# Gated linear and stick-breaking attention layer with product-key expert feed-forward

A Trainium2 kernel in raw Bass, and a series of changes to it. Each change is traced through the code, then its result is given.

The kernel projects the inputs, runs gated linear attention in chunks of 64 and stick-breaking attention in blocks of 128, then mixes, adds the residual and normalises into `x_sb`. A feed-forward phase follows: for each of four blocks and eight heads the vector engine picks 16 experts, the Pool queue gathers their rows into an eight-slot ring `rows`, and the engines process them in groups of four. Per group the vector engine forms `dots`, the scalar engine applies Gelu, `weigh` multiplies by the gates, `diagonals` builds scaled identity tiles, and `values` accumulates them against the rows into two PSUM banks per block. Routing for the next block is interleaved with the current block's groups. Each engine runs its own program, and counting semaphores such as `landed`, `gelu_done`, `w_done`, `diag_done` and `v_done` order them.

## The inputs

The reference program's inputs, by name, type and shape:

~~~text
x: float32 [1, 512, 1024]
w_in: float32 [1, 1024, 3088]
w_gla_gate: float32 [1, 16, 256]
b_gla_gate: float32 [1, 256]
gla_norm_g: float32 [1, 4, 128]
sb_norm_g: float32 [1, 8, 64]
w_out: float32 [1, 1024, 1024]
ln1_g: float32 [1, 1024]
ln1_b: float32 [1, 1024]
peer_w_query: float32 [1, 1024, 2048]
peer_sub_keys: float32 [1, 8, 2, 128, 128]
peer_u: float32 [1, 16384, 1024]
peer_v: float32 [1, 16384, 1024]
ln2_g: float32 [1, 1024]
ln2_b: float32 [1, 1024]
~~~

## The kernel

This version passes the check below.

~~~python
from contextlib import ExitStack
import concourse.bass as bass
from concourse import mybir
F32 = mybir.dt.float32
U32 = mybir.dt.uint32
ALU = mybir.AluOpType
ACT = mybir.ActivationFunctionType
AX_X = mybir.AxisListType.X
P = 128
D = 1024
SEQ = 512
NB = SEQ // P
KC = D // P
GH, GDK, GDV, GC = 4, 64, 128, 64
RANK = 16
GATE_TEMP = 16.0
SH, SD = 8, 64
PH, NKEYS, TOPK = 8, 128, 16
QW = 2 * P
SLOTS = PH * TOPK
ALPHA = 2.0 ** 0.25
EPS = 1e-5
LOWEST = -3.0e38
RING = 8
GROUP = 4
GROUPS = TOPK // GROUP
C_QK, C_VG, C_GG, C_A, C_QS, C_KS, C_VS = 0, 512, 1024, 1536, 1552, 2064, 2576
W_GROUPS = [C_QK, C_VG, C_GG, C_QS, C_KS, C_VS]
WBUFS = 3
class Steps:
    def __init__(self, eng, sem):
        self.eng, self.sem, self.n = eng, sem, 0
    def __call__(self, ins):
        self.n += 1
        ins.then_inc(self.sem, 1)
    def wait(self):
        self.eng.wait_ge(self.sem, self.n)
    def restart(self):
        if self.n:
            self.wait()
        self.eng.sem_clear(self.sem)
        self.n = 0
def hybrid_layer(nc, x, xT, w_in, w_gate, b_gate, gains, w_out, ln, w_query, keysT, experts, out):
    ctx = ExitStack()
    with ctx:
        def sb(name, shape, dt=F32):
            return ctx.enter_context(nc.sbuf_tensor(name, shape, dt))
        def sem(name):
            return ctx.enter_context(nc.semaphore(name))
        bank = [ctx.enter_context(nc.psum_tensor(f"bank{i}", [P, 512], F32)) for i in range(8)]
        x_sb = sb("x_sb", [P, NB, D])
        x1T = sb("x1T", [P, KC, P])
        ln_sb = sb("ln_sb", [P, 4, D])
        gains_sb = sb("gains_sb", [P, D])
        ring = sb("ring", [P, RING * 2 * D])
        big = sb("big", [P, KC * PH * QW])
        keys = sb("keys", [P, 2 * PH * NKEYS])
        scr = sb("scr", [P, 6144])
        ident = sb("ident", [P, P])
        neg_tri = sb("neg_tri", [P, P])
        neg_one = sb("neg_one", [P, P])
        before = sb("before", [P, P])
        chunk_mask = sb("chunk_mask", [P, P])
        carry = sb("carry", [P, SEQ])
        iota16 = sb("iota16", [P, TOPK])
        bg_sb = sb("bg_sb", [P, 2])
        stats = sb("stats", [P, 2, 6])
        mv = sb("mv", [P, 2])
        rstd = sb("rstd", [P, 1])
        ms = sb("ms", [P, GH + SH])
        xT_sb = ring[:, 0:KC * SEQ].rearrange("p (k t) -> p k t", k=KC)
        w_buf = [ring[:, (i + 1) * 4096:(i + 2) * 4096].rearrange("p (k n) -> p k n", k=KC)
                 for i in range(WBUFS)]
        wa_sb = scr[:, 4096:4096 + KC * RANK].rearrange("p (k n) -> p k n", k=KC)
        wg_sb = scr[0:RANK, 4096 + KC * RANK:4096 + KC * RANK + 256]
        qgT = big[:, 0:1024].rearrange("p (h t) -> p h t", h=2)
        kgT = big[:, 1024:2048].rearrange("p (h t) -> p h t", h=2)
        qsT = big[:, 2048:4096].rearrange("p (h t) -> p h t", h=4)
        ksT = big[:, 4096:6144].rearrange("p (h t) -> p h t", h=4)
        vg = big[:, 6144:8192].rearrange("p (b n) -> p b n", b=NB)
        gg = big[:, 8192:10240].rearrange("p (b n) -> p b n", b=NB)
        vs = big[:, 10240:12288].rearrange("p (b n) -> p b n", b=NB)
        aT = big[0:RANK, 12288:12800]
        kin = big[:, 12800:13824].rearrange("p (h t) -> p h t", h=2)
        oT = big[:, 13824:14848].rearrange("p (k t) -> p k t", k=KC)
        attm = big[:, 14848:15360].rearrange("p (r h t) -> p r h t", r=2, h=2)
        wo_sb = ring[:, 0:8192].rearrange("p (k n) -> p k n", k=KC)
        wT = ring[:, 8192:12288].rearrange("p (r c n) -> p r c n", r=2, c=NB)
        sp = ring[:, 12288:16384].rearrange("p (r c n) -> p r c n", r=2, c=NB)
        o_n = keys[:, 0:1024]
        kstT = keys[:, 1024:2048].rearrange("p (b h n) -> p b h n", b=NB, h=2)
        cum = scr[:, 0:1024].rearrange("p (h t) -> p h t", h=2)
        ecum = scr[:, 1024:2048].rearrange("p (h t) -> p h t", h=2)
        t1 = scr[:, 2048:3072].rearrange("p (h t) -> p h t", h=2)
        t2 = scr[:, 3072:4096].rearrange("p (h t) -> p h t", h=2)
        state = scr[:, 4096:6144].rearrange("p (c h n) -> p c h n", c=8, h=2)
        lse = scr[:, 0:2048].rearrange("p (c n) -> p c n", c=NB)
        zmin = scr[:, 2048:2560]
        sq = scr[:, 2560:3584]
        egate = scr[:, 3584:4096]
        wq_sb = big[:, :].rearrange("p (k n) -> p k n", k=KC)
        rows = [ring[:, i * 2 * D:(i + 1) * 2 * D] for i in range(RING)]
        q_sb = scr[:, 0:256]
        qT_sb = scr[:, 256:512].rearrange("p (s t) -> p s t", s=2)
        sc = scr[:, 512:768].rearrange("p (s n) -> p s n", s=2)
        sc2 = scr[:, 768:1024].rearrange("p (s n) -> p s n", s=2)
        cand = scr[:, 1024:1280]
        cand2 = scr[:, 1280:1536]
        onehot = scr[:, 1536:2048].rearrange("p (s k a) -> p s k a", s=2, k=TOPK)
        diag = scr[:, 2048:3072].rearrange("p (s n) -> p s n", s=RING)
        gates = scr[:, 3072:3328]
        top = scr[:, 3328:3360].rearrange("p (s k) -> p s k", s=2)
        topf = scr[:, 3360:3392].rearrange("p (s k) -> p s k", s=2)
        posf = scr[:, 3392:3424].rearrange("p (s k) -> p s k", s=2)
        sel = scr[:, 3424:3456].rearrange("p (s k) -> p s k", s=2)
        best = scr[:, 3456:3472]
        eb = scr[:, 3472:3488]
        nbest = scr[:, 3488:3489]
        esum = scr[:, 3489:3490]
        gate_now = scr[:, 3496:3512]
        dots = scr[:, 3512:3520].rearrange("p (s k) -> p s k", s=2)
        acts = scr[:, 3520:3528].rearrange("p (s k) -> p s k", s=2)
        wts = scr[:, 3528:3536].rearrange("p (s k) -> p s k", s=2)
        y2 = scr[:, 4096:5120]
        zeros = scr[:, 5120:5632]
        topi = sb("topi", [P, 2, TOPK], U32)
        pos = sb("pos", [P, 2, TOPK], U32)
        idx = sb("idx", [P, 2 * SLOTS], U32)
        idx_now = sb("idx_now", [P, 2, GROUP], U32)
        xT_in, wa_in, x_in, consts_in, wo_in, wq_in, keys_in = (
            sem(n) for n in ("xT_in", "wa_in", "x_in", "consts_in", "wo_in", "wq_in", "keys_in"))
        w_in_sem = [sem(f"w_in{i}") for i in range(WBUFS)]
        made, filled = sem("made"), sem("filled")
        proj_group, proj_tile, ev_act, ev_dve = (sem(n) for n in ("proj_group", "proj_tile", "ev_act", "ev_dve"))
        act_steps, dve_steps, pool_steps = (sem(n) for n in ("act_steps", "dve_steps", "pool_steps"))
        u_ready, uabs, umin, uexp, cumd, ecumd, kst_exp, dlast, qk_ready, kst_T, kst_copied, su_ready, st_ready = (
            sem(n) for n in ("u_ready", "uabs", "umin", "uexp", "cumd", "ecumd", "kst_exp", "dlast", "qk_ready",
                             "kst_T", "kst_copied", "su_ready", "st_ready"))
        z_ready, l_ready, sp_ready, zc_ready, zmin_ready, w_exp, w_masked, att_ready, attm_ready, av_ready, go_ready = (
            sem(n) for n in ("z_ready", "l_ready", "sp_ready", "zc_ready", "zmin_ready", "w_exp", "w_masked",
                             "att_ready", "attm_ready", "av_ready", "go_ready"))
        o_copied, ms_ready, rs_ready, eg_ready, on_ready, oT_ready, oT_copied, mix_ready, var1, rstd1, x1_ready = (
            sem(n) for n in ("o_copied", "ms_ready", "rs_ready", "eg_ready", "on_ready", "oT_ready", "oT_copied",
                             "mix_ready", "var1", "rstd1", "x1_ready"))
        x1T_done, x1T_copied, q_done, q_copied, qT_done, qT_copied, sc_done, sc_copied, best_ready, gexp, routed = (
            sem(n) for n in ("x1T_done", "x1T_copied", "q_done", "q_copied", "qT_done", "qT_copied", "sc_done",
                             "sc_copied", "best_ready", "gexp", "routed"))
        landed = [sem(f"landed{i}") for i in range(RING)]
        dot_done, gelu_done, w_done, diag_done, v_done, ffn_done, var2, rstd2, y_ready, stored = (
            sem(n) for n in ("dot_done", "gelu_done", "w_done", "diag_done", "v_done", "ffn_done", "var2", "rstd2",
                             "y_ready", "stored"))
        tiles = []
        for g, c in enumerate(W_GROUPS):
            for j in range(4):
                if c == C_QK:
                    tiles.append((g, "w", j, (qgT, kgT)[j // 2][:, j % 2, :], 1.0))
                elif c == C_QS:
                    tiles.append((g, "w", j, qsT[:, j, :], SD ** -0.5))
                elif c == C_KS:
                    tiles.append((g, "w", j, ksT[:, j, :], 1.0))
                else:
                    tiles.append((g, "x", j, {C_VG: vg, C_GG: gg, C_VS: vs}[c][:, j, :], 1.0))
            if g == 0:
                tiles.append((0, "a", 0, aT, 1.0))
        NT = len(tiles)
        block = ctx.enter_context(nc.Block())
        def zi(b, par, c):
            return sum(2 * (i + 1) for i in range(b)) + par * (b + 1) + (b - c)
        ZB = 4
        units = lambda b, h: b * PH + h
        @block.sync
        def _(sp_eng):
            xT_v = xT.rearrange("(k p) t -> p k t", p=P)
            w_v = w_in.rearrange("(k p) n -> p k n", p=P)
            sp_eng.dma_start(xT_sb, xT_v).then_inc(xT_in, 16)
            for g, c in enumerate(W_GROUPS):
                if g >= WBUFS:
                    sp_eng.wait_ge(proj_group, g - WBUFS + 1)
                sp_eng.dma_start(w_buf[g % WBUFS], w_v[:, :, c:c + 512]).then_inc(w_in_sem[g % WBUFS], 16)
                if g == 0:
                    with nc.allow_non_contiguous_dma(reason="16 columns"):
                        sp_eng.dma_start(wa_sb, w_v[:, :, C_A:C_A + RANK]).then_inc(wa_in, 16)
                    sp_eng.dma_start(wg_sb, w_gate).then_inc(wa_in, 16)
                    sp_eng.dma_start(bg_sb[:], b_gate).then_inc(wa_in, 16)
            sp_eng.dma_start(x_sb[:], x.rearrange("(b p) d -> p b d", p=P)).then_inc(x_in, 16)
            sp_eng.dma_start(gains_sb[:], gains.partition_broadcast(P)).then_inc(consts_in, 16)
            for i in range(4):
                sp_eng.dma_start(ln_sb[:, i, :], ln[i:i + 1, :].rearrange("a d -> (a d)").partition_broadcast(P)).then_inc(consts_in, 16)
            sp_eng.wait_ge(proj_group, len(W_GROUPS))
            sp_eng.dma_start(wo_sb, w_out.rearrange("(k p) n -> p k n", p=P)).then_inc(wo_in, 16)
            sp_eng.wait_ge(mix_ready, NB)
            sp_eng.dma_start(keys[:], keysT).then_inc(keys_in, 16)
            sp_eng.dma_start(wq_sb, w_query.rearrange("(k p) n -> p k n", p=P)).then_inc(wq_in, 16)
            out_v = out.rearrange("(b p) d -> b p d", p=P)
            for b in range(NB):
                sp_eng.wait_ge(y_ready, b + 1)
                sp_eng.dma_start(out_v[b], y2).then_inc(stored, 16)
            sp_eng.wait_ge(stored, 16 * NB)
        @block.gpsimd
        def _(pool):
            g = nc.gpsimd
            st = Steps(pool, pool_steps)
            g.memset(ident[:], 0.0)
            g.memset(neg_one[:], -1.0)
            g.memset(neg_tri[:], -1.0)
            g.memset(before[:], 1.0)
            g.memset(chunk_mask[:], 1.0)
            g.memset(carry[:], 1.0)
            st(g.iota(iota16[:], [[1, TOPK]], base=0, channel_multiplier=0, allow_small_or_imprecise_dtypes=True))
            st.wait()
            g.affine_select(out=ident[:], in_=ident[:], compare_op=ALU.not_equal, fill=1.0, base=0,
                            pattern=[[-1, P]], channel_multiplier=1)
            g.affine_select(out=neg_tri[:], in_=neg_tri[:], compare_op=ALU.is_ge, fill=0.0, base=0,
                            pattern=[[-1, P]], channel_multiplier=1)
            g.affine_select(out=before[:], in_=before[:], compare_op=ALU.is_gt, fill=0.0, base=0,
                            pattern=[[1, P]], channel_multiplier=-1)
            g.memset(carry[:, :].rearrange("p (c t) -> p c t", t=GC)[:, :, 0:1], 0.0)
            st(g.affine_select(out=chunk_mask[:], in_=chunk_mask[:], compare_op=ALU.is_ge, fill=0.0, base=0,
                               pattern=[[1, P]], channel_multiplier=-1))
            st.wait()
            g.affine_select(out=chunk_mask[:, GC:P], in_=chunk_mask[:, GC:P], compare_op=ALU.is_ge, fill=0.0, base=-GC,
                            pattern=[[0, GC]], channel_multiplier=1).then_inc(made, 1)
            for b in range(NB):
                st.restart()
                with pool.Fori(0, PH) as h:
                    for grp in range(GROUPS):
                        half = grp % 2
                        if grp == 0:
                            pool.wait_ge(routed, h + (b * PH + 1))
                        pool.wait_ge(v_done, h * GROUPS + (b * PH * GROUPS + grp + 1))
                        st(g.tensor_copy(idx_now[:, half, :], idx[:, bass.ds(h * TOPK + ((b % 2) * SLOTS + grp * GROUP), GROUP)]))
                        st.wait()
                        for k in range(GROUP):
                            s = half * GROUP + k
                            g.indirect_dma_start(rows[s], None, experts, bass.IndirectOffsetOnAxis(
                                ap=idx_now[:, half, k:k + 1], axis=0)).then_inc(landed[s], 16)
                    st.restart()
        @block.tensor
        def _(pe):
            t = nc.tensor
            pe.wait_ge(xT_in, 16)
            for i, (grp, side, j, _, _) in enumerate(tiles):
                if side == "a":
                    pe.wait_ge(wa_in, 48)
                elif j == 0:
                    pe.wait_ge(w_in_sem[grp % WBUFS], 16 * (grp // WBUFS + 1))
                if i >= 8:
                    pe.wait_ge((ev_act, ev_dve)[i % 2], (i - 8) // 2 + 1)
                w = w_buf[grp % WBUFS]
                for k in range(KC):
                    if side == "w":
                        mm = t.matmul(bank[i % 8][:], w[:, k, j * P:(j + 1) * P], xT_sb[:, k, :], start=k == 0, stop=k == KC - 1)
                    elif side == "x":
                        mm = t.matmul(bank[i % 8][:], xT_sb[:, k, j * P:(j + 1) * P], w[:, k, :], start=k == 0, stop=k == KC - 1)
                    else:
                        mm = t.matmul(bank[i % 8][0:RANK, :], wa_sb[:, k, :], xT_sb[:, k, :], start=k == 0, stop=k == KC - 1)
                mm.then_inc(proj_tile, 1)
                if i + 1 == NT or (tiles[i + 1][0] != grp):
                    pe.wait_ge(proj_tile, i + 1)
                    pe.sem_inc(proj_group, 1)
            pe.wait_ge(ev_act, (NT + 1) // 2)
            pe.wait_ge(ev_dve, NT // 2)
            for hp in range(2):
                t.matmul(bank[hp][:], wg_sb[:, hp * P:(hp + 1) * P], aT, start=True, stop=True).then_inc(u_ready, 1)
            pe.wait_ge(qk_ready, 1)
            pe.wait_ge(made, 1)
            for b in range(NB):
                for hp in range(2):
                    i = 2 * b + hp
                    mm = t.transpose(bank[2 + i // 4][:, (i % 4) * P:(i % 4 + 1) * P], kgT[:, hp, b * P:(b + 1) * P], ident[:])
                    if i % 4 == 3:
                        mm.then_inc(kst_T, 1)
            pe.wait_ge(kst_copied, 2)
            for c in range(7):
                if c >= 4:
                    pe.wait_ge(st_ready, c - 3)
                b, r = c // 2, (c % 2) * GC
                for h in range(GH):
                    hp, q = h // 2, (h % 2) * GDK
                    mm = t.matmul(bank[4 + c % 4][q:q + GDK, hp * GDV:(hp + 1) * GDV], kstT[r:r + GC, b, hp, q:q + GDK],
                                  vg[r:r + GC, b, h * GDV:(h + 1) * GDV], start=True, stop=True)
                mm.then_inc(su_ready, 1)
            for b in range(NB):
                for par in range(2):
                    r = par * SD
                    for c in range(b, -1, -1):
                        n = zi(b, par, c)
                        z = bank[n % ZB]
                        if n < ZB:
                            pe.wait_ge(st_ready, 7)
                        else:
                            pe.wait_ge(w_exp, n - ZB + 1)
                        for j in range(4):
                            mm = t.matmul(z[:, j * P:(j + 1) * P], ksT[r:r + SD, j, c * P:(c + 1) * P],
                                          qsT[r:r + SD, j, b * P:(b + 1) * P], start=j == 0, stop=False, skip_group_check=True)
                        mm.then_inc(z_ready, 1)
                    for c in range(b, -1, -1):
                        n = zi(b, par, c)
                        pe.wait_ge(sp_ready, n + 1)
                        for c2 in range(b, c, -1):
                            t.matmul(bank[n % ZB][:], neg_one[:], sp[:, par, c2, :], start=False, stop=False, skip_group_check=True)
                        t.matmul(bank[n % ZB][:], neg_tri[:], sp[:, par, c, :], start=False, stop=True,
                                 skip_group_check=True).then_inc(zc_ready, 1)
                if b:
                    pe.wait_ge(x1_ready, b)
                for h in range(GH):
                    hp, par = h // 2, h % 2
                    q = par * GDK
                    mm = t.matmul(bank[5 + par][:, hp * P:(hp + 1) * P], kin[q:q + GDK, hp, b * P:(b + 1) * P],
                                  qgT[q:q + GDK, hp, b * P:(b + 1) * P], start=True, stop=True)
                mm.then_inc(att_ready, 1)
                pe.wait_ge(w_exp, zi(b, 1, 0) + 1)
                pe.wait_ge(w_masked, 2 * (b + 1))
                for h in range(SH):
                    j, par = h // 2, h % 2
                    for c in range(b + 1):
                        mm = t.matmul(bank[4][:, h * SD:(h + 1) * SD], wT[:, par, c, j * P:(j + 1) * P],
                                      vs[:, c, h * SD:(h + 1) * SD], start=c == 0, stop=c == b)
                mm.then_inc(av_ready, 1)
                pe.wait_ge(attm_ready, b + 1)
                for h in range(GH):
                    hp, par = h // 2, h % 2
                    q, ob = par * GDK, bank[7 if par == 0 else 5]
                    mm = t.matmul(ob[:, hp * GDV:(hp + 1) * GDV], attm[:, par, hp, :], vg[:, b, h * GDV:(h + 1) * GDV],
                                  start=True, stop=False, skip_group_check=True)
                    for r in range(2):
                        c = 2 * b + r
                        if c:
                            mm = t.matmul(ob[r * GC:(r + 1) * GC, hp * GDV:(hp + 1) * GDV],
                                          qgT[q:q + GDK, hp, c * GC:(c + 1) * GC], state[q:q + GDK, c, hp, :],
                                          start=False, stop=True, skip_group_check=True)
                mm.then_inc(go_ready, 1)
                pe.wait_ge(on_ready, b + 1)
                for k in range(KC):
                    mm = t.transpose(bank[6 + k // 4][:, (k % 4) * P:(k % 4 + 1) * P], o_n[:, k * P:(k + 1) * P], ident[:])
                    if k % 4 == 3:
                        mm.then_inc(oT_ready, 1)
                pe.wait_ge(oT_copied, 2 * (b + 1))
                pe.wait_ge(wo_in, 16)
                for n in range(2):
                    for k in range(KC):
                        mm = t.matmul(bank[4 + n][:], oT[:, k, :], wo_sb[:, k, n * 512:(n + 1) * 512], start=k == 0, stop=k == KC - 1)
                mm.then_inc(mix_ready, 1)
            def transpose_x1(b):
                pe.wait_ge(x1_ready, b + 1)
                pe.wait_ge(sc_copied, b * PH + 1)
                for k in range(KC):
                    mm = t.transpose(bank[6 + k // 4][:, (k % 4) * P:(k % 4 + 1) * P], x_sb[:, b, k * P:(k + 1) * P], ident[:])
                mm.then_inc(x1T_done, 1)
                pe.wait_ge(x1T_copied, b + 1)
            def query(h, u0):
                u = h + u0
                for k in range(KC):
                    mm = t.matmul(bank[4][:, 0:QW], x1T[:, k, :], wq_sb[:, k, bass.ds(h * QW, QW)], start=k == 0, stop=k == KC - 1)
                mm.then_inc(q_done, 1)
            def query_T(h, u0):
                pe.wait_ge(q_copied, h + (u0 + 1))
                for s in range(2):
                    mm = t.transpose(bank[5][:, s * P:(s + 1) * P], q_sb[:, s * P:(s + 1) * P], ident[:])
                mm.then_inc(qT_done, 1)
            def scores(h, u0):
                pe.wait_ge(qT_copied, h + (u0 + 1))
                pe.wait_ge(sc_copied, h + (u0 + 1))
                for s in range(2):
                    mm = t.matmul(bank[6][:, s * P:(s + 1) * P], qT_sb[:, s, :], keys[:, bass.ds(h * QW + s * P, P)], start=True, stop=True)
                mm.then_inc(sc_done, 1)
            def values(h, b, grp):
                half = grp % 2
                pe.wait_ge(diag_done, h * GROUPS + (b * PH * GROUPS + grp + 1))
                for k in range(GROUP):
                    s = half * GROUP + k
                    for n in range(2):
                        mm = t.matmul(bank[2 * (b % 2) + n][:], diag[:, s, :], rows[s][:, D + n * 512:D + (n + 1) * 512],
                                      start=False, stop=False, skip_group_check=True)
                mm.then_inc(v_done, 1)
            pe.wait_ge(wq_in, 16)
            pe.wait_ge(keys_in, 16)
            transpose_x1(0)
            with pe.Fori(0, PH) as h:
                query(h, 0)
                query_T(h, 0)
                scores(h, 0)
            pe.wait_ge(filled, 1)
            for b in range(NB):
                if b >= 2:
                    pe.wait_ge(ffn_done, b - 1)
                for n in range(2):
                    mm = t.matmul(bank[2 * (b % 2) + n][:], zeros[:, 0:P], zeros, start=True, stop=False, skip_group_check=True)
                    if b == 0:
                        mm.then_inc(v_done, 1)
                if b < NB - 1:
                    transpose_x1(b + 1)
                with pe.Fori(0, PH) as h:
                    u0 = (b + 1) * PH
                    route = b < NB - 1
                    if route:
                        query(h, u0)
                    values(h, b, 0)
                    if route:
                        query_T(h, u0)
                    values(h, b, 1)
                    if route:
                        scores(h, u0)
                    values(h, b, 2)
                    values(h, b, 3)
        @block.scalar
        def _(act):
            a = nc.scalar
            st = Steps(act, act_steps)
            for i, (_, side, _, dst, scale) in enumerate(tiles):
                if i % 2 == 0:
                    act.wait_ge(proj_tile, i + 1)
                    src = bank[i % 8][0:RANK, :] if side == "a" else bank[i % 8][:]
                    a.activation(dst, src, ACT.Copy, scale=scale).then_inc(ev_act, 1)
            for hp in range(2):
                act.wait_ge(u_ready, hp + 1)
                a.activation(t1[:, hp, :], bank[hp][:], ACT.Abs, bias=bg_sb[:, hp:hp + 1]).then_inc(uabs, 1)
            act.wait_ge(uabs, 2)
            st(a.activation(t1, t1, ACT.Exp, scale=-1.0))
            st.wait()
            a.activation(t1, t1, ACT.Ln, bias=1.0).then_inc(uexp, 1)
            act.wait_ge(cumd, 2)
            a.activation(ecum, cum, ACT.Exp, scale=1.0 / GATE_TEMP).then_inc(ecumd, 1)
            a.activation(t1, cum, ACT.Exp, scale=-1.0 / GATE_TEMP).then_inc(ecumd, 1)
            act.wait_ge(dlast, 1)
            a.activation(t2, t2, ACT.Exp, scale=1.0 / GATE_TEMP).then_inc(kst_exp, 1)
            for i in range(2):
                act.wait_ge(kst_T, i + 1)
                a.activation(kstT[:, 2 * i:2 * i + 2], bank[2 + i][:].rearrange("p (b h n) -> p b h n", b=2, h=2),
                             ACT.Copy).then_inc(kst_copied, 1)
            act.wait_ge(st_ready, 7)
            for b in range(NB):
                for par in range(2):
                    for c in range(b, -1, -1):
                        n = zi(b, par, c)
                        act.wait_ge(z_ready, n + 1)
                        if par or b:
                            act.wait_ge(sp_ready, zi(b, par, b))
                        st(a.activation(lse[:, c, :], bank[n % ZB][:], ACT.Abs))
                        st.wait()
                        st(a.activation(lse[:, c, :], lse[:, c, :], ACT.Exp, scale=-1.0))
                        st.wait()
                        a.activation(lse[:, c, :], lse[:, c, :], ACT.Ln, bias=1.0).then_inc(l_ready, 1)
                    if b:
                        act.wait_ge(av_ready, b)
                    for c in range(b, -1, -1):
                        n = zi(b, par, c)
                        if c == b:
                            act.wait_ge(zmin_ready, 2 * b + par + 1)
                            a.activation(wT[:, par, c, :], zmin, ACT.Exp).then_inc(w_exp, 1)
                        else:
                            act.wait_ge(zc_ready, n + 1)
                            a.activation(wT[:, par, c, :], bank[n % ZB][:], ACT.Exp).then_inc(w_exp, 1)
                act.wait_ge(av_ready, b + 1)
                if b:
                    act.wait_ge(oT_ready, 2 * b)
                a.activation(o_n[:, 512:1024], bank[4][:], ACT.Copy).then_inc(o_copied, 1)
                act.wait_ge(go_ready, b + 1)
                o_v = o_n[:, 0:512].rearrange("p (h r n) -> p h r n", h=2, r=2)
                for par in range(2):
                    a.activation(o_v[:, :, par, :], bank[7 if par == 0 else 5][:, 0:256].rearrange("p (h n) -> p h n", h=2),
                                 ACT.Copy).then_inc(o_copied, 1)
                if b:
                    act.wait_ge(x1_ready, b)
                a.activation(egate, gg[:, b, :], ACT.Exp, scale=-1.0).then_inc(eg_ready, 1)
                act.wait_ge(ms_ready, b + 1)
                st(a.activation(ms[:], ms[:], ACT.Ln))
                st.wait()
                a.activation(ms[:], ms[:], ACT.Exp, scale=-0.5).then_inc(rs_ready, 1)
                for i in range(2):
                    act.wait_ge(oT_ready, 2 * b + i + 1)
                    a.activation(oT[:, 4 * i:4 * i + 4, :], bank[6 + i][:].rearrange("p (k n) -> p k n", k=4),
                                 ACT.Copy).then_inc(oT_copied, 1)
                act.wait_ge(var1, b + 1)
                st(a.activation(rstd[:], rstd[:], ACT.Ln))
                st.wait()
                a.activation(rstd[:], rstd[:], ACT.Exp, scale=-0.5).then_inc(rstd1, 1)
            def copy_x1T(b):
                act.wait_ge(x1T_done, b + 1)
                st(a.activation(x1T[:, 0:4, :], bank[6][:].rearrange("p (k n) -> p k n", k=4), ACT.Copy))
                st(a.activation(x1T[:, 4:8, :], bank[7][:].rearrange("p (k n) -> p k n", k=4), ACT.Copy))
                st.wait()
                act.sem_inc(x1T_copied, 1)
            def copy_q(h, u0):
                act.wait_ge(q_done, h + (u0 + 1))
                a.activation(q_sb, bank[4][:, 0:QW], ACT.Copy).then_inc(q_copied, 1)
            def copy_qT(h, u0):
                act.wait_ge(qT_done, h + (u0 + 1))
                a.activation(qT_sb, bank[5][:, 0:QW].rearrange("p (s n) -> p s n", s=2), ACT.Copy).then_inc(qT_copied, 1)
            def gate_exp(h, u0):
                act.wait_ge(best_ready, h + (u0 + 1))
                a.activation(eb, best, ACT.Exp, bias=nbest, accum_out=esum).then_inc(gexp, 1)
            def gelu(h, b, grp):
                act.wait_ge(dot_done, h * GROUPS + (b * PH * GROUPS + grp + 1))
                a.activation(acts[:, grp % 2, :], dots[:, grp % 2, :], ACT.Gelu).then_inc(gelu_done, 1)
            def diagonals(h, b, grp):
                act.wait_ge(w_done, h * GROUPS + (b * PH * GROUPS + grp + 2))
                act.wait_ge(v_done, h * GROUPS + (b * PH * GROUPS + grp + 1))
                for k in range(GROUP):
                    s = (grp % 2) * GROUP + k
                    ins = a.activation(diag[:, s, :], ident[:], ACT.Copy, scale=wts[:, grp % 2, k:k + 1])
                ins.then_inc(diag_done, 1)
            copy_x1T(0)
            with act.Fori(0, PH) as h:
                copy_q(h, 0)
                copy_qT(h, 0)
                gate_exp(h, 0)
            for b in range(NB):
                route = b < NB - 1
                if route:
                    copy_x1T(b + 1)
                with act.Fori(0, PH) as h:
                    u0 = (b + 1) * PH
                    gelu(h, b, 0)
                    diagonals(h, b, 0)
                    if route:
                        copy_q(h, u0)
                    gelu(h, b, 1)
                    diagonals(h, b, 1)
                    if route:
                        copy_qT(h, u0)
                    gelu(h, b, 2)
                    diagonals(h, b, 2)
                    gelu(h, b, 3)
                    diagonals(h, b, 3)
                    if route:
                        gate_exp(h, u0)
                act.wait_ge(var2, b + 1)
                st(a.activation(rstd[:], rstd[:], ACT.Ln))
                st.wait()
                a.activation(rstd[:], rstd[:], ACT.Exp, scale=-0.5).then_inc(rstd2, 1)
        @block.vector
        def _(dve):
            v = nc.vector
            st = Steps(dve, dve_steps)
            for i, (_, side, _, dst, scale) in enumerate(tiles):
                if i % 2 == 1:
                    dve.wait_ge(proj_tile, i + 1)
                    src = bank[i % 8][0:RANK, :] if side == "a" else bank[i % 8][:]
                    v.tensor_scalar(dst, src, scale, None, ALU.mult).then_inc(ev_dve, 1)
            for hp in range(2):
                dve.wait_ge(uabs, hp + 1)
                st(v.tensor_scalar(t2[:, hp, :], bank[hp][:], bg_sb[:, hp:hp + 1], 0.0, ALU.add, ALU.min))
            st.wait()
            dve.wait_ge(uexp, 1)
            st(v.tensor_tensor(t2, t2, t1, ALU.subtract))
            st.wait()
            dve.wait_ge(made, 1)
            for hp in range(2):
                v.tensor_tensor_scan(cum[:, hp, :], carry[:], t2[:, hp, :], 0.0, ALU.mult, ALU.add).then_inc(cumd, 1)
            dve.wait_ge(cumd, 2)
            for hp in range(2):
                c_v = cum[:, hp, :].rearrange("p (c t) -> p c t", t=GC)
                ins = v.tensor_tensor(t2[:, hp, :].rearrange("p (c t) -> p c t", t=GC),
                                      c_v[:, :, GC - 1:GC].to_broadcast([P, SEQ // GC, GC]), c_v, ALU.subtract)
            ins.then_inc(dlast, 1)
            dve.wait_ge(ecumd, 2)
            dve.wait_ge(ev_act, (NT + 1) // 2)
            st(v.tensor_tensor(kin, kgT, t1, ALU.mult))
            st(v.scalar_tensor_tensor(out=qgT, in0=qgT, scalar=GDK ** -0.5, in1=ecum, op0=ALU.mult, op1=ALU.mult))
            dve.wait_ge(kst_exp, 1)
            st.wait()
            v.tensor_tensor(kgT, kgT, t2, ALU.mult).then_inc(qk_ready, 1)
            for c in range(7):
                dve.wait_ge(su_ready, c + 1)
                for hp in range(2):
                    su = bank[4 + c % 4][:, hp * GDV:(hp + 1) * GDV]
                    if c == 0:
                        ins = v.tensor_copy(state[:, 1, hp, :], su)
                    else:
                        if hp == 0:
                            dve.wait_ge(st_ready, c)
                        ins = v.scalar_tensor_tensor(out=state[:, c + 1, hp, :], in0=state[:, c, hp, :],
                                                     scalar=ecum[:, hp, (c + 1) * GC - 1:(c + 1) * GC], in1=su,
                                                     op0=ALU.mult, op1=ALU.add)
                ins.then_inc(st_ready, 1)
            def layer_norm(y, b, g_row, var_sem, rstd_sem, dst, done):
                for n in range(2):
                    st(v.bn_stats(stats[:, n, :], y[:, n * 512:(n + 1) * 512]))
                st.wait()
                st(v.bn_aggr(mv[:], stats[:]))
                st.wait()
                v.tensor_scalar(rstd[:], mv[:, 1:2], EPS, None, ALU.add).then_inc(var_sem, 1)
                dve.wait_ge(rstd_sem, b + 1)
                st(v.tensor_scalar(y, y, mv[:, 0:1], rstd[:], ALU.subtract, ALU.mult))
                st.wait()
                st(v.tensor_tensor(y, y, ln_sb[:, g_row, :], ALU.mult))
                st.wait()
                v.tensor_tensor(dst, y, ln_sb[:, g_row + 1, :], ALU.add).then_inc(done, 1)
            for b in range(NB):
                for par in range(2):
                    for c in range(b, -1, -1):
                        n = zi(b, par, c)
                        dve.wait_ge(l_ready, n + 1)
                        if b:
                            dve.wait_ge(zc_ready, zi(b, 0, b))
                        if c == b:
                            st(v.scalar_tensor_tensor(out=sp[:, par, c, :], in0=bank[n % ZB][:], scalar=0.0,
                                                      in1=lse[:, c, :], op0=ALU.max, op1=ALU.add))
                            st.wait()
                            s_v = sp[:, par, c, :].rearrange("p (j q) -> p j q", j=4)
                            v.tensor_tensor(s_v, s_v, before[:, None, :].to_broadcast([P, 4, P]), ALU.mult).then_inc(sp_ready, 1)
                        else:
                            v.scalar_tensor_tensor(out=sp[:, par, c, :], in0=bank[n % ZB][:], scalar=0.0,
                                                   in1=lse[:, c, :], op0=ALU.max, op1=ALU.add).then_inc(sp_ready, 1)
                    n = zi(b, par, b)
                    dve.wait_ge(zc_ready, n + 1)
                    if n:
                        dve.wait_ge(w_exp, n)
                    v.tensor_scalar(zmin, bank[n % ZB][:], 0.0, None, ALU.min).then_inc(zmin_ready, 1)
                    dve.wait_ge(w_exp, n + 1)
                    w_v = wT[:, par, b, :].rearrange("p (j q) -> p j q", j=4)
                    v.tensor_tensor(w_v, w_v, before[:, None, :].to_broadcast([P, 4, P]), ALU.mult).then_inc(w_masked, 1)
                dve.wait_ge(att_ready, b + 1)
                if b:
                    dve.wait_ge(go_ready, b)
                for par in range(2):
                    ins = v.tensor_tensor(attm[:, par], bank[5 + par][:, 0:256].rearrange("p (h t) -> p h t", h=2),
                                          chunk_mask[:, None, :].to_broadcast([P, 2, P]), ALU.mult)
                ins.then_inc(attm_ready, 1)
                dve.wait_ge(o_copied, 3 * (b + 1))
                st(v.tensor_tensor(sq, o_n, o_n, ALU.mult))
                st.wait()
                st(v.tensor_reduce(ms[:, 0:GH], sq[:, 0:512].rearrange("p (h n) -> p h n", h=GH), AX_X, ALU.add))
                st(v.tensor_reduce(ms[:, GH:], sq[:, 512:].rearrange("p (h n) -> p h n", h=SH), AX_X, ALU.add))
                st.wait()
                st(v.tensor_scalar(ms[:, 0:GH], ms[:, 0:GH], 1.0 / GDV, EPS, ALU.mult, ALU.add))
                st(v.tensor_scalar(ms[:, GH:], ms[:, GH:], 1.0 / SD, EPS, ALU.mult, ALU.add))
                st.wait()
                dve.sem_inc(ms_ready, 1)
                dve.wait_ge(eg_ready, b + 1)
                st(v.tensor_scalar(egate, egate, 1.0, None, ALU.add))
                st.wait()
                st(v.reciprocal(egate, egate))
                st.wait()
                st(v.tensor_tensor(egate, egate, gg[:, b, :], ALU.mult))
                dve.wait_ge(rs_ready, b + 1)
                og = o_n[:, 0:512].rearrange("p (h n) -> p h n", h=GH)
                os_ = o_n[:, 512:1024].rearrange("p (h n) -> p h n", h=SH)
                st(v.tensor_tensor(og, og, ms[:, 0:GH, None].to_broadcast([P, GH, GDV]), ALU.mult))
                st(v.tensor_tensor(os_, os_, ms[:, GH:, None].to_broadcast([P, SH, SD]), ALU.mult))
                st.wait()
                if b == 0:
                    dve.wait_ge(consts_in, 80)
                    dve.wait_ge(x_in, 16)
                st(v.tensor_tensor(o_n, o_n, gains_sb[:], ALU.mult))
                st.wait()
                v.tensor_tensor(o_n[:, 0:512], o_n[:, 0:512], egate, ALU.mult).then_inc(on_ready, 1)
                dve.wait_ge(mix_ready, b + 1)
                for n in range(2):
                    xs = x_sb[:, b, n * 512:(n + 1) * 512]
                    st(v.scalar_tensor_tensor(out=xs, in0=xs, scalar=ALPHA, in1=bank[4 + n][:], op0=ALU.mult, op1=ALU.add))
                st.wait()
                layer_norm(x_sb[:, b, :], b, 0, var1, rstd1, x_sb[:, b, :], x1_ready)
            v.memset(zeros, 0.0).then_inc(filled, 1)
            dve.sem_inc(sc_copied, 1)
            dve.sem_inc(w_done, 1)
            def copy_scores(h, u0):
                dve.wait_ge(sc_done, h + (u0 + 1))
                st(v.tensor_copy(sc, bank[6][:, 0:QW].rearrange("p (s n) -> p s n", s=2)))
                st.wait()
                dve.sem_inc(sc_copied, 1)
            def top16(src, src2, vals, where):
                st.wait()
                st(v.max(vals[:, 0:8], src))
                st.wait()
                st(v.max_index(where[:, 0:8], vals[:, 0:8], src))
                st(v.match_replace(src2, vals[:, 0:8], src, LOWEST))
                st.wait()
                st(v.max(vals[:, 8:16], src2))
                st.wait()
                st(v.max_index(where[:, 8:16], vals[:, 8:16], src2))
            def candidates(h, u0):
                st.wait()
                st(v.tensor_tensor(cand.rearrange("p (i j) -> p i j", i=TOPK),
                                   top[:, 0, :, None].to_broadcast([P, TOPK, TOPK]),
                                   top[:, 1, None, :].to_broadcast([P, TOPK, TOPK]), ALU.add))
                top16(cand, cand2, best, pos[:, 0, :])
                st.wait()
                v.tensor_scalar(nbest, best[:, 0:1], -1.0, None, ALU.mult).then_inc(best_ready, 1)
            def finish_route(h, b, u0):
                par = (b % 2) * SLOTS
                st(v.tensor_scalar(pos[:, 1, :], pos[:, 0, :], TOPK - 1, None, ALU.bitwise_and))
                st(v.tensor_copy(topf, topi[:]))
                st.wait()
                st(v.tensor_scalar(pos[:, 0, :], pos[:, 0, :], 4, None, ALU.logical_shift_right))
                st.wait()
                st(v.tensor_copy(posf, pos[:]))
                st.wait()
                for s in range(2):
                    st(v.tensor_tensor(onehot[:, s], posf[:, s, :, None].to_broadcast([P, TOPK, TOPK]),
                                       iota16[:, None, :].to_broadcast([P, TOPK, TOPK]), ALU.is_equal))
                st.wait()
                for s in range(2):
                    st(v.tensor_tensor(onehot[:, s], onehot[:, s], topf[:, s, None, :].to_broadcast([P, TOPK, TOPK]), ALU.mult))
                st.wait()
                st(v.tensor_reduce(sel, onehot, AX_X, ALU.add))
                st.wait()
                st(v.scalar_tensor_tensor(out=idx[:, bass.ds(h * TOPK + par, TOPK)], in0=sel[:, 0, :], scalar=float(NKEYS),
                                          in1=sel[:, 1, :], op0=ALU.mult, op1=ALU.add))
                dve.wait_ge(gexp, h + (u0 + 1))
                st(v.reciprocal(esum, esum))
                st.wait()
                st(v.tensor_scalar(gates[:, bass.ds(h * TOPK + par, TOPK)], eb, esum, None, ALU.mult))
                st.wait()
                dve.sem_inc(routed, 1)
            def dot(h, b, grp):
                half = grp % 2
                for k in range(GROUP):
                    s = half * GROUP + k
                    dve.wait_ge(landed[s], h * (16 * GROUPS // 2) + (16 * (b * PH * GROUPS // 2 + grp // 2 + 1)))
                    u = rows[s][:, 0:D]
                    ins = v.tensor_tensor_reduce(u, u, x_sb[:, b, :], 1.0, 0.0, ALU.mult, ALU.add, dots[:, half, k:k + 1])
                ins.then_inc(dot_done, 1)
            def weigh(h, b, grp):
                half = grp % 2
                dve.wait_ge(gelu_done, h * GROUPS + (b * PH * GROUPS + grp + 1))
                v.tensor_tensor(wts[:, half, :], acts[:, half, :], gate_now[:, grp * GROUP:(grp + 1) * GROUP],
                                ALU.mult).then_inc(w_done, 1)
            st.restart()
            with dve.Fori(0, PH) as h:
                copy_scores(h, 0)
                top16(sc[:, 0, :], sc2[:, 0, :], top[:, 0, :], topi[:, 0, :])
                top16(sc[:, 1, :], sc2[:, 1, :], top[:, 1, :], topi[:, 1, :])
                candidates(h, 0)
                finish_route(h, 0, 0)
                st.restart()
            for b in range(NB):
                route = b < NB - 1
                u0 = (b + 1) * PH
                with dve.Fori(0, PH) as h:
                    dot(h, b, 0)
                    dve.wait_ge(w_done, h * GROUPS + (b * PH * GROUPS + 1))
                    st(v.tensor_copy(gate_now, gates[:, bass.ds(h * TOPK + (b % 2) * SLOTS, TOPK)]))
                    st.wait()
                    weigh(h, b, 0)
                    dot(h, b, 1)
                    weigh(h, b, 1)
                    dot(h, b, 2)
                    if route:
                        copy_scores(h, u0)
                        top16(sc[:, 0, :], sc2[:, 0, :], top[:, 0, :], topi[:, 0, :])
                    weigh(h, b, 2)
                    dot(h, b, 3)
                    if route:
                        top16(sc[:, 1, :], sc2[:, 1, :], top[:, 1, :], topi[:, 1, :])
                    weigh(h, b, 3)
                    if route:
                        candidates(h, u0)
                        finish_route(h, b + 1, u0)
                    st.restart()
                dve.wait_ge(v_done, 2 + (b + 1) * PH * GROUPS)
                if b:
                    dve.wait_ge(stored, 16 * b)
                for n in range(2):
                    st(v.scalar_tensor_tensor(out=y2[:, n * 512:(n + 1) * 512], in0=x_sb[:, b, n * 512:(n + 1) * 512],
                                              scalar=ALPHA, in1=bank[2 * (b % 2) + n][:], op0=ALU.mult, op1=ALU.add))
                st.wait()
                dve.sem_inc(ffn_done, 1)
                layer_norm(y2, b, 2, var2, rstd2, y2, y_ready)
                st.restart()
def kernel(**inputs):
    import numpy as _np
    import concourse.bacc as _bacc
    from concourse import mybir as _mybir
    from concourse.bass_utils import run_bass_kernel_spmd as _run
    i = {k: _np.asarray(v) for k, v in inputs.items()}
    x = i["x"].reshape(512, 1024)
    laid = {
        "x": x,
        "xT": x.T,
        "w_in": i["w_in"][0],
        "w_gate": i["w_gla_gate"][0],
        "b_gate": i["b_gla_gate"].reshape(2, 128).T,
        "gains": _np.concatenate([i["gla_norm_g"].reshape(512), i["sb_norm_g"].reshape(512)]),
        "w_out": i["w_out"][0],
        "ln": _np.stack([i[k].reshape(1024) for k in ("ln1_g", "ln1_b", "ln2_g", "ln2_b")]),
        "w_query": i["peer_w_query"][0],
        "keysT": i["peer_sub_keys"].reshape(16, 128, 128).transpose(2, 0, 1).reshape(128, 2048),
        "experts": _np.concatenate([i["peer_u"][0], i["peer_v"][0]], axis=1),
    }
    nc = _bacc.Bacc("TRN2", target_bir_lowering=False, num_devices=1)
    arrays, args = {}, []
    for name, a in laid.items():
        a = _np.ascontiguousarray(a)
        arrays[f"in_{name}_dram"] = a
        args.append(nc.dram_tensor(f"in_{name}_dram", a.shape, _mybir.dt.from_np(a.dtype), kind="ExternalInput").ap())
    args.append(nc.dram_tensor("out_0_dram", (512, 1024), _mybir.dt.float32, kind="ExternalOutput").ap())
    hybrid_layer(nc, *args)
    r = _run(nc, [arrays], core_ids=[0])
    return r.results[0]["out_0_dram"].reshape(1, 512, 1024)
~~~

## The check

Each version is built for the chip and then run in the instruction-level simulator with its race detector on. The run must end, and the outputs must be finite and agree with the reference within bounds. A version can fail by a data race (a PSUM bank conflict among them), a semaphore race, a deadlock, NaN or inf, wrong values, a read of memory that it has not written, or a refusal by the build. The simulator fills memory that was never written with NaN and refuses most reads of bytes that still belong to an earlier tile.

## Change 1, to the kernel above

~~~diff
--- before.py
+++ after.py
@@ -494,7 +494,7 @@
                 act.wait_ge(dot_done, h * GROUPS + (b * PH * GROUPS + grp + 1))
                 a.activation(acts[:, grp % 2, :], dots[:, grp % 2, :], ACT.Gelu).then_inc(gelu_done, 1)
             def diagonals(h, b, grp):
-                act.wait_ge(w_done, h * GROUPS + (b * PH * GROUPS + grp + 2))
+                act.wait_ge(w_done, h * GROUPS + (b * PH * GROUPS + grp + 1))
                 act.wait_ge(v_done, h * GROUPS + (b * PH * GROUPS + grp + 1))
                 for k in range(GROUP):
                     s = (grp % 2) * GROUP + k
@@ -654,7 +654,6 @@
                 layer_norm(x_sb[:, b, :], b, 0, var1, rstd1, x_sb[:, b, :], x1_ready)
             v.memset(zeros, 0.0).then_inc(filled, 1)
             dve.sem_inc(sc_copied, 1)
-            dve.sem_inc(w_done, 1)
             def copy_scores(h, u0):
                 dve.wait_ge(sc_done, h + (u0 + 1))
                 st(v.tensor_copy(sc, bank[6][:, 0:QW].rearrange("p (s n) -> p s n", s=2)))
@@ -730,7 +729,6 @@
                 u0 = (b + 1) * PH
                 with dve.Fori(0, PH) as h:
                     dot(h, b, 0)
-                    dve.wait_ge(w_done, h * GROUPS + (b * PH * GROUPS + 1))
                     st(v.tensor_copy(gate_now, gates[:, bass.ds(h * TOPK + (b % 2) * SLOTS, TOPK)]))
                     st.wait()
                     weigh(h, b, 0)
@@ -748,6 +746,7 @@
                     if route:
                         candidates(h, u0)
                         finish_route(h, b + 1, u0)
+                    dve.wait_ge(w_done, h * GROUPS + (b * PH + 1) * GROUPS)
                     st.restart()
                 dve.wait_ge(v_done, 2 + (b + 1) * PH * GROUPS)
                 if b:
~~~

The change removes the initial increment of `w_done`, lowers the count in `diagonals` by one, and moves the wait guarding `gate_now` to the loop's end. Two things are to be checked: whether the loop-end wait orders each new copy into `gate_now` after all four `weigh` reads of the old one, and whether `diagonals` reads `wts` only after its own group's `weigh` has finished.

Each `weigh` adds 1 to `w_done`, which now starts at 0. After the fourth `weigh` of iteration (b, h) the total issued is 32b + 4h + 4. The loop-end wait asks for `h * GROUPS + (b * PH + 1) * GROUPS`, the same number, so it passes only when all four readers of `gate_now` have completed. The next `st(v.tensor_copy(gate_now, ...))` comes after it on the same engine, across a block boundary too. All four calls precede the wait, and the `gelu` calls they need do not depend on it.

Let G = 32b + 4h + grp. `diagonals` waits for G + 1 increments. The `weigh` of group G + 1 needs `gelu` G + 1, which stands behind `diagonals` G on the scalar engine, so the G + 1 increments are exactly groups 0 to G. The same half of `wts` is next written in group G + 2. Its gather waits for `v_done` G + 3, which is the 2 initial counts plus `values` 0 to G, and `values` G waited for `diag_done` G + 1. The weights are written before `diagonals` reads them and stay in place until it is done.

Verdict: it passes the check.

Result: the version passed the check.

## Change 2, to the kernel above

~~~diff
--- before.py
+++ after.py
@@ -380,7 +380,6 @@
                 query(h, 0)
                 query_T(h, 0)
                 scores(h, 0)
-            pe.wait_ge(filled, 1)
             for b in range(NB):
                 if b >= 2:
                     pe.wait_ge(ffn_done, b - 1)
~~~

The change deletes the tensor engine's wait on `filled` ahead of the zero matmuls that open the accumulation in each block's banks. Two things are to be checked: whether the waits on `sc_copied` that remain place the memset of `zeros` before the first matmul that reads it, and whether banks 0 and 1 have had their last earlier reads when those matmuls write them.

`v.memset(zeros, 0.0)` is followed by `dve.sem_inc(sc_copied, 1)`, a sequencer instruction. The Trainium skill, "PSUM — Partial Sum Buffer", says such an increment can fire while earlier engine work is in flight, so that first count alone proves nothing. In the routing loop, though, `scores` waits for `h + (u0 + 1)`, 1 to 8. Counts 2 to 8 come from `copy_scores` for heads 0 to 6, each after `st.wait()` on its completed `tensor_copy`. Those copies stand behind the memset in the vector engine's strict FIFO. The tensor engine passes count 8 before leaving the loop, so the memset is complete when the first zero matmul reads `zeros`.

Bank 0 last held attention tile 16 and bank 1 tile 17. Tile 16 is read by the vector engine into `zmin`, which the scalar engine consumes before its `w_exp` increment. Tile 17 is read by the scalar engine's `Exp` carrying the next increment. At b = 3 the tensor engine waits for `zi(b, 1, 0) + 1` = 20, covering both. The routing loop uses banks 4, 5 and 6, so banks 0 and 1 are free.

Verdict: it passes the check.

Result: the version passed the check.

## Change 3, on top of change 1

~~~diff
--- before.py
+++ after.py
@@ -729,6 +729,7 @@
                 u0 = (b + 1) * PH
                 with dve.Fori(0, PH) as h:
                     dot(h, b, 0)
+                    dve.wait_ge(w_done, h * GROUPS + (b * PH * GROUPS + 1))
                     st(v.tensor_copy(gate_now, gates[:, bass.ds(h * TOPK + (b % 2) * SLOTS, TOPK)]))
                     st.wait()
                     weigh(h, b, 0)
~~~

The change adds a vector-engine wait on `w_done`, for `h * GROUPS + (b * PH * GROUPS + 1)`, between `dot(h, b, 0)` and the copy into `gate_now`. Two things are to be checked: whether the `weigh` calls issued before that wait bring `w_done` to its count, and whether the copy into `gate_now` follows the last `weigh` read of the previous iteration's gates.

In the version it starts from, `w_done` begins at 0 and is raised only by `weigh`, once per group. On entry to iteration (b, h) the calls already issued number 32b + 4h. The added wait asks for `h * GROUPS + (b * PH * GROUPS + 1)`, which is 32b + 4h + 1. At b = 0, h = 0 that is 1 against a count of 0.

The increment that would satisfy it belongs to `weigh(h, b, 0)`, three lines further down the same vector-engine program, so the engine waits for its own later instruction. Nobody else can move it: the scalar engine finishes `gelu(0, 0, 0)` and stops in `diagonals` at `w_done` 1, the tensor engine stops in `values` at `diag_done` 1, and the gathers stop at `v_done` 3 after filling two groups.

For `gate_now`, the loop-end wait for `h * GROUPS + (b * PH + 1) * GROUPS` already covers all four `weigh` reads of an iteration, so the next copy would be ordered behind them. Program flow never gets there: the first trip's copy stands behind the wait that cannot pass.

Verdict: it deadlocks.

Result: the version deadlocked.

~~~text
DeadlockException: Deadlock detected!
simulate(): machine quiescent with 37 timeline(s) still parked — deadlock:
  Core 0: DVE waits for an instruction of its own.
  The program has branches, so an instruction said to be still to come may never run.
  Core 0: DVE is stuck at I-3525 (FusedRegOps, just before kernel.py:733): w_done (Sem175) is 0 and must be >= 1. DVE I-2870 (TensorTensor, kernel.py:717) would add 1, but comes 3 instructions after this wait, on the same engine; 15 more instructions would add to it.
  Core 0: PL is stuck at I
~~~

## Change 4, on top of change 1

~~~diff
--- before.py
+++ after.py
@@ -494,7 +494,7 @@
                 act.wait_ge(dot_done, h * GROUPS + (b * PH * GROUPS + grp + 1))
                 a.activation(acts[:, grp % 2, :], dots[:, grp % 2, :], ACT.Gelu).then_inc(gelu_done, 1)
             def diagonals(h, b, grp):
-                act.wait_ge(w_done, h * GROUPS + (b * PH * GROUPS + grp + 1))
+                act.wait_ge(w_done, h * GROUPS + (b * PH * GROUPS + grp + 2))
                 act.wait_ge(v_done, h * GROUPS + (b * PH * GROUPS + grp + 1))
                 for k in range(GROUP):
                     s = (grp % 2) * GROUP + k
~~~

The change raises by one the `w_done` count that `diagonals` waits for, from `grp + 1` to `grp + 2` in its last term. Two things are to be checked: whether the `weigh` that supplies that count can run before the scalar engine passes this wait to its next `gelu`, and whether `wts[:, grp % 2, :]` still holds this group's weights when `diagonals` reads it.

In the version it starts from, `w_done` begins at 0 and each `weigh` adds 1. `diagonals` for group 0 of block 0, head 0 now waits for 0 + 0 + 2. `weigh(h, b, 0)` brings the count to 1. The second increment belongs to `weigh(h, b, 1)`, which waits for `gelu_done` 2. That comes from `gelu(h, b, 1)`, placed after `diagonals(h, b, 0)` in the scalar engine's program.

So the scalar engine holds at `w_done` 1 needing 2, and the vector engine, having run `dot(h, b, 1)` on rows gathered under `v_done` 2, holds at `gelu_done` 1 needing 2. Each owes the other the missing count. The tensor engine waits behind them for `diag_done` to reach 1.

`wts[:, 0, :]` is next written by `weigh(h, b, 2)`, behind the blocked `weigh(h, b, 1)`, so group 0's weights stay intact. A second fault lies at the end: the last group asks for 28 + 96 + 3 + 2 = 129, while 4 × 8 × 4 calls of `weigh` give 128. The first group of the first head stops the run before that one is met.

Verdict: it deadlocks.

Result: the version deadlocked.

~~~text
DeadlockException: Deadlock detected!
simulate(): machine quiescent with 38 timeline(s) still parked — deadlock:
  Core 0: ACT waits for DVE, DVE waits for ACT.
  The program has branches, so an instruction said to be still to come may never run.
  Core 0: ACT is stuck at I-2161 (EventSemaphore, just before kernel.py:501): w_done (Sem175) is 1 and must be >= 2. DVE I-2877 (TensorTen
~~~
